# A change to a kernel

A Trainium2 kernel in raw Bass. Each change is traced through the code before it is run; then its result is given, and at the end why.

## The inputs

From the reference program:

~~~python
D_MODEL = 1024
BATCH = 1
SEQ = 128
DEPTH = 2
DEC_BATCH = 1
DEC_SEQ = 128
PAST_LEN = 128
GRID_W = 64
HEAD_DIM = 64
ROPE_THETA = 10000.0
ROPE_FREQS = HEAD_DIM // 4
Q_BLOCK = 128
RMS_EPS = 1e-6
N_EVEN = (DEPTH + 1) // 2
N_ODD = DEPTH // 2
A_Q_HEADS = 8
A_KV_HEADS = 2
A_GROUP = A_Q_HEADS // A_KV_HEADS
B_HEADS = 4
B_V_DIM = 2 * HEAD_DIM
A_Q_W = A_Q_HEADS * HEAD_DIM
A_KV_W = A_KV_HEADS * HEAD_DIM
B_QK_W = B_HEADS * 2 * HEAD_DIM
B_V_W = B_HEADS * B_V_DIM
AB_IN = A_Q_W + 2 * A_KV_W + 2 * B_QK_W + B_V_W
AB_OUT = A_Q_W + B_V_W
AB_SPLITS = (A_Q_W, A_Q_W + A_KV_W, A_Q_W + 2 * A_KV_W, A_Q_W + 2 * A_KV_W + B_QK_W,
             A_Q_W + 2 * A_KV_W + 2 * B_QK_W)
C_HEADS = 16
C_WIDTH = C_HEADS * HEAD_DIM
NA_ROWS = 8
NA_COLS = 16
N_EXPERTS = 16
N_GROUPS = 4
EXPERTS_PER_GROUP = N_EXPERTS // N_GROUPS
TOP_K = 2
D_EXPERT = 1024
kernel_name = 'hybrid_diffusion_prefix_step'
F32 = jnp.float32
~~~

The reference program's inputs, by name, type and shape:

~~~text
x_prompt: float32 [1, 128, 1024]
x_sample: float32 [1, 128, 1024]
cache_a_k: float32 [1, 1, 128, 2, 64]
cache_a_v: float32 [1, 1, 128, 2, 64]
cache_b_k: float32 [1, 1, 128, 4, 2, 64]
cache_b_v: float32 [1, 1, 128, 4, 128]
cache_c_k: float32 [1, 1, 128, 16, 64]
cache_c_v: float32 [1, 1, 128, 16, 64]
c: float32 [1, 1024]
c_ctx: float32 [1024]
w_mod: float32 [2, 1024, 6144]
b_mod: float32 [2, 6144]
norm_mix: float32 [2, 1024]
norm_ffn: float32 [2, 1024]
w_in_ab: float32 [1, 1024, 2304]
w_out_ab: float32 [1, 1024, 1024]
a_q_norm: float32 [1, 64]
a_k_norm: float32 [1, 64]
b_q_norm: float32 [1, 64]
b_k_norm: float32 [1, 64]
lam_q1: float32 [1, 64]
lam_k1: float32 [1, 64]
lam_q2: float32 [1, 64]
lam_k2: float32 [1, 64]
b_subln: float32 [1, 128]
w_in_c: float32 [1, 1024, 3072]
w_out_c: float32 [1, 1024, 1024]
c_q_norm: float32 [1, 64]
c_k_norm: float32 [1, 64]
c_rpb: float32 [1, 16, 15, 31]
w_router: float32 [1024, 16]
b_router: float32 [16]
w_gate: float32 [2, 16, 1024, 1024]
w_up: float32 [2, 16, 1024, 1024]
w_down: float32 [2, 16, 1024, 1024]
~~~

## The kernel

This version passes the check below. Parts that the changes do not touch are left out, as marked.

~~~python
import numpy as np
import concourse.bass as bass
from concourse import mybir
from contextlib import ExitStack
F32 = mybir.dt.float32
I32 = mybir.dt.int32
ALU = mybir.AluOpType
ACT = mybir.ActivationFunctionType
AX = mybir.AxisListType
D = 1024
P = 128
DC = D // P
TT = 2
LAYERS = 2
HD = 64
GRID_W = 64
# ... lines 17 to 21 left out
NE, NG, EG = 16, 4, 4
NA_COLS = 16
LAM_INIT = 0.2
MASKED = -1.0e30
UC = 512
SLOTS = 6
CAP = 64
ROUNDS_MAX = TT * P // CAP
PAIRS = NE // 2
# ... lines 31 to 36 stand in the diff
                  ("upper", P), ("ones", P), ("iota", CAP), ("selg", 8), ("rev8", P),
                  ("negrev", P), ("low4", 16), ("cos", HD), ("ssin", HD), ("thr", ROUNDS_MAX - 1),
# ... lines 39 to 41 left out
NCONST = _at
NFIRST = CONST["upper"][0]
def constants():
    c = np.zeros((P, NCONST), np.float32)
    def block(name):
        at, n = CONST[name]
        return c[:, at:at + n]
    row, lane = np.arange(P)[:, None], np.arange(P)[None, :]
    block("ident")[:] = row == lane
    block("upper")[:] = row < lane
# ... lines 52 to 58 left out
    block("rev8")[:] = (row == back[None, :]) / SCALE
    col = np.arange(P) % GRID_W
    first = np.clip(col - NA_COLS // 2, 0, GRID_W - NA_COLS)
    inside = (col[None, :] >= first[:, None]) & (col[None, :] < first[:, None] + NA_COLS)
# ... lines 63 to 79 left out
IN_UNITS = {l: -(-QKV_COLS[l] // UC) for l in QKV_COLS}
# ... lines 81 to 88 left out
FILL = {
    0: {"head": [("in", 4, 1), ("in", 0, 0), ("in", 1, 0)],
        "keys": [("in", 2, 0)],
        "scores": [("in", 3, 0)],
        0: [("in", 4, 0), ("mod", 0, 1, 0)],
        1: [("T", 0), ("mod", 0, 1, 1), ("mod", 0, 1, 2), ("mod", 0, 1, 3)],
        2: [("modT", 1), ("mod", 0, 2, 0), ("mod", 0, 2, 1)],
        3: [("gb", 0, 1), ("gb", 1, 1), ("mod", 0, 2, 2), ("oT", 1), ("mod", 0, 2, 3)],
# ... lines 97 to 100 left out
        (7,): [("mod", 1, 0, 0)],
        7: [("hT", 1, 1), ("wo", 0, 0), ("rt", 1), ("wo", 1, 0), ("mod", 1, 0, 1),
            ("hT", 1, 0), ("mod", 1, 0, 2), ("rt", 0), ("mod", 1, 0, 3), ("nextT",), ("pos",)]},
    1: {"head": [("in", 4, 1), ("in", 5, 1)],
        "keys": [("in", 0, 0), ("in", 1, 0)],
# ... lines 106 to 112 stand in the diff
        (6,): [("gb", 0, 0)],
        6: [("gb", 1, 0)],
        (7,): [("modT", 2)],
        7: [("hT", 1, 1), ("wo", 0, 0), ("wo", 1, 0), ("rt", 1), ("hT", 1, 0), ("rt", 0), ("pos",)]}}
def banks_of(l, item):
    kind, rest = item[0], item[1:]
    if kind == "mod":
# ... lines 120 to 131 left out
def dense_units(l):
    inputs, out = [("in", l, u) for u in range(IN_UNITS[l])], [("out", l, u) for u in range(2)]
# ... lines 134 to 140 stand in the diff
    return 2 if t == 1 and (l == 1 or b < 2) else 1
def squared_cols(l, u):
# ... lines 143 to 176 left out
def build(nc, a):
    ctx = ExitStack()
    with ctx:
        def sb(name, shape, dt=F32):
            return ctx.enter_context(nc.sbuf_tensor(name, shape, dt))
        def sem(name):
            return ctx.enter_context(nc.semaphore(name))
        ring = [sb(f"ring{i}", [P, DC, UC]) for i in range(SLOTS)]
        flat = [r[:, :, :].rearrange("p c n -> p (c n)") for r in ring]
        rows4 = [r.rearrange("p (c n) -> p c n", c=4) for r in flat]
        rows2 = [r.rearrange("p (c n) -> p c n", c=2) for r in flat]
        x = sb("x", [P, TT, D])
        hT = sb("hT", [P, DC, TT * P])
        work = sb("work", [P, 15360])
        const = sb("const", [P, NCONST])
# ... lines 192 to 201 left out
        early = sb("early", [P, UC])
# ... lines 203 to 229 left out
        def K(name):
            at, n = CONST[name]
            return const[:, at:at + n]
        lamv = early[:, 0:256].rearrange("p (i d) -> p i d", i=4)
        lamw = early[:, 256:384].rearrange("p (i d) -> p i d", i=2)
        subg = early[:, 384:512]
        qkv = [work[:, 3072 * t:3072 * (t + 1)] for t in range(TT)]
        cache = work[:, 6144:8192]
        QT = work[:, 8192:9216].rearrange("p (c q) -> p c q", c=8)
        KT = work[:, 9216:11264].rearrange("p (c k) -> p c k", c=8)
        PR = work[:, 11264:13312].rearrange("p (b h k) -> p b h k", b=2, h=4)
        PTs = work[:, 13312:15360].rearrange("p (b h q) -> p b h q", b=2, h=8)
        rot = work[:, 11264:13312]
        vecs, bvec = work[0:6, 13312:13312 + D], work[0:12, 13312 + D:13312 + 2 * D]
        bias = gbuf[:, :, :].rearrange("p c n -> p (c n)").rearrange("p (h k) -> p h k", h=16)
        def xn(kind, t):
            if kind:
                return tmp[:, :, :].rearrange("p u n -> p (u n)")
            return work[:, 11264 + D * t:11264 + D * (t + 1)]
        def oT(l, t, c, n=1):
            at = 3072 * t + P * c + (2304 - 4 * P if l == 0 and c >= 4 else 0)
            return work[:, at:at + n * P]
        ahead = [work[:, at:at + 4 * D].rearrange("p (c n) -> p c n", c=4) for at in (7168, 3072)]
        def kept_rows(e, c, j):
            if e == 0:
# ... lines 255 to 261 stand in the diff
        sg = work[:, 0:1024]
        hid = sg
        yd = work[:, 14080:15104]
        def htok(t):
            return work[:, 12288 - D * t:13312 - D * t]
        pick = work[:, 13312:13568].rearrange("p (t s) -> p t s", t=2)
        gpick = work[:, 13568:13824].rearrange("p (t s) -> p t s", t=2)
# ... lines 269 to 274 stand in the diff
        last_ld = [[sem(f"last_loaded{l}_{h}") for h in range(2)] for l in range(LAYERS)]
        ahead_ld = [[sem(f"ahead_loaded{l}_{e}") for e in range(2)] for l in range(LAYERS)]
        ld_first, ld_const, ld_vec, ld_gb, ld_small, ld_router = (
            sem(n) for n in ("ld_first_const", "ld_const", "ld_vec", "ld_gate_bias", "ld_small", "ld_router"))
        ld_x = [sem(f"ld_x{t}") for t in range(TT)]
        ld_cache = [sem(f"ld_cache{l}") for l in range(LAYERS)]
        ld_bias = sem("ld_bias")
        turns = sem("turns")
        out_kv = [sem(f"out_kv{l}") for l in range(LAYERS)]
        out_y = sem("out_y")
        cleared = sem("cleared")
        sig_ready, cond_ready, lam_dot, lam_exp, lam_ready = (
            sem(n) for n in ("sig_ready", "cond_ready", "lam_dot", "lam_exp", "lam_ready"))
        mod_used, mod_emptied, mod_ready, gates_taken = (
            sem(n) for n in ("mod_used", "mod_emptied", "mod_ready", "gates_taken"))
        power_asked, power_taken = sem("power_asked"), sem("power_taken")
        ssq_ready, xn_ready, x_ready = sem("ssq_ready"), sem("xn_ready"), sem("x_ready")
        copied, squares, normed, bias_masked = sem("qkv_copied"), sem("squares"), sem("qk_normed"), sem("bias_masked")
        max_ready, shared, o_ready = (sem(n) for n in ("max_ready", "probs_shared", "o_ready"))
        logit_max, mask_ready, rounds_ready = (sem(n) for n in ("logit_max", "mask_ready", "rounds_ready"))
        dve_step = sem("dve_step")
        M = [{n: sem(f"{n}{l}") for n in (
            "up_done", "picked", "gathered", "hg_ready", "sig_done", "hid_done", "scattered", "y_added",
            "gates_spread", "gates_ready", "kept_loaded0", "kept_loaded1", "gt_done", "gt_ready", "ht_done", "ht_ready", "yd0_ready", "yd1_ready", "gate_half", "up_half", "down_half", "gate_taken")} for l in range(LAYERS)]
        powers = {}
        for l in range(LAYERS):
            n = SQUARED[l] // HD
            powers["norm", l, 0, 1], powers["norm", l, 0, 0] = ss[:, 1:2], ss[:, 0:1]
# ... lines 303 to 305 left out
            powers["norm", l, 1, 1], powers["norm", l, 1, 0] = ss[:, 1:2], ss[:, 0:1]
# ... lines 307 to 314 left out
        for j in psum_jobs():
            if j is None:
                after_loop.update(range(k, k + 7))
            else:
                k += 1
        units = dense_units(0) + dense_units(1)
# ... lines 321 to 330 stand in the diff
            return projected.index(name) + 1
        def read_at(g):
            if units[g][0] == "mod":
                l, group, k = units[g][1:]
                return mod_used, 12 * l + 4 * group + k + 1
# ... lines 336 to 357 left out
        def _(sp):
            def load(g):
                u, slot = units[g], dense_slot(g)
                if u[0] == "mod":
                    l, group, k = u[1:]
                    src = a["w_mod"][l].rearrange("(p r) n -> p r n", r=8)[:, 2 * k:2 * k + 2, GC * group:GC * (group + 1)]
                    sp.dma_start(rows2[slot][:, :, :], src).then_inc(dense_ld[slot], 16)
                else:
                    sp.dma_start(ring[slot][:, :, 0:unit_cols(u)], unit_src(u)).then_inc(dense_ld[slot], 16)
            def experts(l):
                def load(k, at, to, loaded):
                    w, half = [(a["w_gate"], 0), (a["w_gate"], 1), (a["w_up"], 0), (a["w_up"], 1),
                               (a["w_down"], 0), (a["w_down"], 1)][k // 2]
                    flat_w = w[l].rearrange("e k n -> (e k n)")[bass.ds(at, D * D)]
# ... lines 372 to 381 stand in the diff
                        load_in_turn(k, at[k % 2], n * MOE_UNITS + (k + 1))
                def last_units(n):
                    at = [(2 * (PAIRS - 1) + e) * D * D for e in range(2)]
                    for k in range(MOE_UNITS - 2):
                        load_in_turn(k, at[k % 2], n * MOE_UNITS + (k + 1))
# ... lines 387 to 393 stand in the diff
                            cols = slice(2 * D * half, 2 * D * (half + 1))
                            sp.dma_start(flat[slot][:, cols], src[:, cols]).then_inc(last_ld[l][half], 16)
                def load_first(k):
                    slot = (MOE_AT[l] + k) % SLOTS
                    sp.wait_ge(*read_at((N0 if l == 0 else len(units)) - SLOTS + k))
                    load(k, (k % 2) * D * D, flat[slot], moe_ld[l][slot])
                def load_ahead(e):
                    load(SLOTS + e, e * D * D, ahead[e].rearrange("p c n -> p (c n)"), ahead_ld[l][e])
                def load_kept(e, c, j=None):
                    src = a["w_down"][l].rearrange("e k n -> (e k n)")[e * D * D:(e + 1) * D * D].rearrange("(h p r) -> h p r", h=2, p=P)[0]
                    for half in (0, 1) if j is None else (j,):
                        at = D * c + UC * half
                        sp.dma_start(kept_rows(e, c, half), src[:, at:at + UC]).then_inc(M[l][f"kept_loaded{e}"], 16)
# ... lines 407 to 410 left out
                sp.wait_ge(filled, fill(("S", l) + turn(l, TURNS - 1) + (1,)))
                load_ahead(0)
                load_kept(0, 3)
                sp.wait_ge(filled, fill(("wo", l, 1, 1)))
                load_ahead(1)
                sp.wait_ge(*emptied_by(("wo", l, 1, 1)))
                load_kept(1, 0)
                if l == 0:
                    sp.wait_ge(filled, fill(("oT", 0, 0)))
                load_kept(1, 3, 0)
                sp.wait_ge(filled, fill(last_value))
                sp.wait_ge(out_kv[l], 64 if l == 0 else 32)
                load_kept(0, 2)
                load_kept(0, 0)
                for k in range(free, SLOTS):
                    load_first(k)
                    if k == free + 1:
                        sp.wait_ge(filled, fill(("wo", l, 1, 0)))
                        load_kept(0, 1)
                        sp.wait_ge(*emptied_by(("wo", l, 1, 0)))
                        load_kept(1, 1)
                sp.wait_ge(filled, fill(("hT", l, 1, 0, 1)))
                load_kept(1, 2)
                sp.wait_ge(gates_taken, 2 * l + 2)
# ... lines 435 to 442 stand in the diff
                with sp.If(more > 0):
                    with sp.Fori(0, more) as r:
                        units_of(r * PAIRS + (PAIRS - 1), PAIRS - 1)
                        with sp.Fori(0, PAIRS - 1) as i:
                            units_of(r * PAIRS + i + PAIRS, i)
# ... lines 448 to 466 stand in the diff
            for g in range(N0, len(units)):
                if g < N0 + SLOTS:
                    sp.wait_ge(moe_used[0], more * (PAIRS * MOE_UNITS) + (PAIRS * MOE_UNITS + g - N0 + 1))
                else:
                    sp.wait_ge(*read_at(g - SLOTS))
                load(g)
            experts(1)
            for t, name in ((1, "y_sample"), (0, "y_prompt")):
                for u in range(2):
                    cols = slice(u * UC, (u + 1) * UC)
                    sp.wait_ge(x_ready, 4 * 3 + 2 * (1 - t) + u + 1)
                    sp.dma_start(a[name][:, cols], x[:, t, cols]).then_inc(out_y, 16)
            sp.wait_ge(out_y, 64)
        @block.gpsimd
        def _(pool):
            pool.memset(cond[:, :, :], 0.0).then_inc(cleared, 1)
            pool.memset(gates[:, :, :], 0.0).then_inc(cleared, 1)
            def power(*which):
                v = powers[which]
                pool.wait_ge(power_asked, list(powers).index(which) + 1)
# ... lines 487 to 500 stand in the diff
                src = src.rearrange("k h s d -> k (h s d)") if len(src.shape) == 4 else src.rearrange("k h d -> k (h d)")
                pool.dma_start(cache[:, at:at + src.shape[1]], src).then_inc(ld_cache[0], 16)
                at += src.shape[1]
            for l in range(LAYERS):
                for kind in range(2):
                    for u in range(2):
                        at, row = (2 + 3 * kind) * D + u * UC, 32 * (2 * kind + u) + 2
                        pool.dma_start(gates[row:row + 1, l, :], a["b_mod"][l:l + 1, at:at + UC]).then_inc(ld_gb, 16)
            pool.dma_start(wr[:, :, :], a["w_router"].rearrange("(p c) e -> p c e", p=P)).then_inc(ld_router, 16)
            pool.dma_start(br[:, :], a["b_router"].partition_broadcast(P)).then_inc(ld_router, 16)
            for l in range(LAYERS):
                if l == 1:
                    power("norm", 1, 0, 1)
                    power("norm", 1, 0, 0)
# ... lines 515 to 518 left out
                    for r in range(2):
                        for r2 in range(2):
                            src = bass.AP(rpb.tensor, rpb.offset + (r2 - r + 7) * 31 + 15 - 63, [[1, 64], [15 * 31, 16], [1, 64]])
                            pool.dma_start(bias[64 * r:64 * r + 64, :, 64 * r2:64 * r2 + 64], src).then_inc(ld_bias, 16)
                power("qk", l, 1)
                power("qk", l, 0)
# ... lines 525 to 532 left out
                if l == 0:
                    power("sub", 0, 1)
                    power("sub", 0, 0)
                power("norm", l, 1, 1)
                power("norm", l, 1, 0)
# ... lines 538 to 540 left out
        def _(pe):
# ... lines 542 to 546 left out
                    pe.wait_ge(*emptied_by(jobs[k - 7][0]))
                return bank_of(name)
# ... lines 549 to 555 stand in the diff
                for i, src in enumerate(parts):
# ... lines 557 to 566 stand in the diff
                            out, cols = sums_bank[rows, :], cols[:, UC * j:UC * (j + 1)]
                        else:
                            out = sums_bank[rows, :].rearrange("m (p c) -> m p c", c=4)
                            cols = cols[:, D * (j // 2):D * (j // 2 + 1)].rearrange("p (q c) -> p q c", c=8)[:, :, 4 * (j % 2):4 * (j % 2) + 4]
                        ins = pe.matmul(out, cond[:, 2 * k + r, :], cols, start=(k, r) == (0, 0), stop=(k, r) == (3, 1),
                                        tile_position=(0, 32 * j))
                ins.then_inc(mod_used, 1)
            def mod_transposed(l, group):
                pe.wait_ge(mod_emptied, 3 * l + group + 1)
                b = bank_free(("modT", l, group))
# ... lines 577 to 579 left out
            def norm(l, kind, t):
                pe.wait_ge(xn_ready, 4 * l + 2 * kind + 2 - t)
                for h in range(2):
                    transposes(("hT", l, kind, t, h), [channels(xn(kind, t), 4 * h + i) for i in range(4)])
            def project(l, u, t):
                w = ring[arrived(("in", l, u))]
# ... lines 586 to 598 left out
            def out_project(l, u, t):
                w = ring[arrived(("out", l, u))]
# ... lines 601 to 710 left out
            def meanwhile(l, point):
                job = {"in": project, "modT": mod_transposed, "gb": gate_rows, "wo": out_project, "rt": logits,
                       "oT": outputs_transposed, "hT": norm, "T": heads_transposed, "pos": positions}
                for item in FILL[l].get(point, []):
                    if item[0] == "mod":
                        mod(*item[1:])
                    elif item[0] == "nextT":
# ... lines 718 to 734 left out
            def experts(l):
                m = M[l]
                def gather(n, first=False):
                    pe.wait_ge(m["picked"], n + 1)
                    for h in range(2):
                        if not first:
# ... lines 741 to 747 left out
                def scatter(n):
                    for h in range(2):
                        pe.wait_ge(m[f"yd{h}_ready"], n)
                        for t in (1, 0):
# ... lines 752 to 770 stand in the diff
                        return (ahead[e] if kept else rows4[slots[e]])[:, c, j * UC:(j + 1) * UC]
                    pe.wait_ge(ready, 2 * n + 1 + h)
                    for j in range(2):
                        if (k, j) == (0, 1):
                            pe.wait_ge(ready, 2 * n + 2)
                        for c in range(4):
                            for e in range(2):
                                ins = pe.matmul(bank[banks[j]][64 * e:64 * e + 64, :], lhs[:, 4 * h + c, 64 * e:64 * e + 64],
# ... lines 779 to 792 stand in the diff
                        for j in range(2):
                            for c in range(2 * half, 2 * half + 2):
                                for e in range(2):
                                    ins = pe.matmul(bank[6 + j][64 * e:64 * e + 64, :], hidT[:, 4 + c, 64 * e:64 * e + 64],
                                                    rows4[slots[e]][:, c, j * UC:(j + 1) * UC],
                                                    start=False, stop=c == 3, tile_position=(0, 64 * e))
                                    if (j, c) == (1, 3):
                                        ins.then_inc(moe_used[l], 1)
# ... lines 801 to 821 left out
                before, behind = ([jobs[k][0] for k in range(last - 6, last + 1) if (bank_of(jobs[k][0]) is bank[1]) == first] for first in (True, False))
                pe.wait_ge(*emptied_by(before[0]))
# ... lines 824 to 833 stand in the diff
                    ins.then_inc(m["gt_done"], 1)
                    product(n, 2, (0, 1), hgT, m["hg_ready"], m["gate_half"])
                    pe.wait_ge(m["gt_ready"], n + 1)
                    if final:
                        pe.wait_ge(m["y_added"], 4 * n + 4)
                        expert_gate_rows(1)
                    product(n, 4, (2, 3), hgT, m["hg_ready"])
                    if final:
# ... lines 842 to 848 stand in the diff
                        gather(n + 1)
                    hidden_transposed(n, 1)
                    product(n, 8, (6, 7), hidT, m["ht_ready"])
                    if final:
                        last_product(n)
                    else:
                        product(n, 10, (6, 7), hidT, m["ht_ready"], m["down_half"])
                pe.sem_inc(m["scattered"], 4)
                gather(0, first=True)
# ... lines 858 to 866 stand in the diff
                return more
            pe.wait_ge(ld_first, 16)
            pe.wait_ge(ld_vec, 80)
            for name, rows in ((("vecT",), vecs), (("bT",), bvec)):
                n, b = rows.shape[0], bank_free(name)
# ... lines 872 to 875 left out
            for k in range(4):
# ... lines 877 to 882 stand in the diff
                norm(l, 0, 1)
                project(l, 0, 1)
                norm(l, 0, 0)
                for u in range(1, 4):
                    project(l, u, 1)
                attention(l)
# ... lines 889 to 894 stand in the diff
                if g:
                    act.wait_ge(filled, fill(("modT",) + divmod(g - 1, 3)))
                    act.wait_ge(gates_taken, 2 * l + max(group - 1, 0))
                act.activation(m4[:, :], sums_bank[:, :], ACT.Copy).then_inc(mod_emptied, 1)
            def norm(l, kind, t):
                done = 4 * (2 * l + kind)
                act.wait_ge(*((ld_x[t], 16) if done == 0 else (x_ready, done - 2 * t)))
                act.activation(xn(kind, t), x[:, t, :], ACT.Square, accum_out=ss[:, t:t + 1]).then_inc(ssq_ready, 1)
# ... lines 903 to 931 left out
            def heads_transposed(l, t):
                own = P * t
                for i in range(2 + K_JOBS[l, t]):
                    name = ("T", l, t, i)
                    act.wait_ge(filled, fill(name))
                    src = bank_of(name)[:, :].rearrange("p (c q) -> p c q", c=4)
# ... lines 938 to 952 left out
                    act.activation(dst, src, ACT.Copy).then_inc(emptied["act"], 1)
# ... lines 954 to 985 left out
            def meanwhile(l, point):
                for item in FILL[l].get(point, []):
                    if item[0] == "in" and engine_of[("qkv", l) + item[1:]] == "act" or item[0] == "in" and squared_cols(l, item[1]):
                        project(l, *item[1:])
                    elif item[0] == "mod" and item[3] == 3:
                        mod(*item[1:3])
                    elif item[0] in ("gb", "oT", "hT", "T"):
                        {"gb": spread_gate, "oT": outputs_transposed, "hT": modulate, "T": heads_transposed}[item[0]](l, *item[1:])
            def attention(l):
# ... lines 995 to 1000 left out
                for j in range(TURNS):
                    probs_transposed(l, j)
                    if j == 6:
                        norm(l, 1, 1)
# ... lines 1005 to 1009 left out
            def experts(l):
                m = M[l]
# ... lines 1012 to 1020 left out
                def sigmoid(n, h):
# ... lines 1022 to 1028 stand in the diff
                    act.activation(GT[:, :, :], bank[3][:, 0:2 * P].rearrange("p (t q) -> p t q", t=2),
                                   ACT.Copy).then_inc(m["gt_ready"], 1)
                    sigmoid(n, 0)
                    sigmoid(n, 1)
                    if final:
                        for i, (t, u) in enumerate(((1, 0), (1, 1), (0, 0), (0, 1))):
                            act.wait_ge(m["gates_spread"], i + 1)
                            act.activation(gbuf[:, 2 * t + u, :], bank[4 + 2 * t + u][:, :], ACT.Copy).then_inc(m["gates_ready"], 1)
                    hidden_transposed(n, 0)
# ... lines 1038 to 1060 stand in the diff
                    project(l, u, 1)
                if l == 0:
# ... lines 1063 to 1068 left out
                norm(l, 1, 0)
# ... lines 1070 to 1073 left out
                if l == 0:
                    mod(1, 0)
                experts(l)
        @block.vector
        def _(dve):
            steps = [0]
            def then(ins):
                steps[0] += 1
                ins.then_inc(dve_step, 1)
                dve.wait_ge(dve_step, steps[0])
# ... lines 1084 to 1088 left out
            def mod(l, group):
                name = ("modT", l, group)
                dve.wait_ge(filled, fill(name))
                columns = bank_of(name)[:, :].rearrange("p (c j s) -> p s j c", c=4, j=4)[:, 0:TT, :, :]
                shaped = [v for v in (2 * group, 2 * group + 1) if v not in (2, 5)]
                for v in shaped:
                    v4, j = v - v // 3, 2 * (v % 2)
                    ins = dve.tensor_tensor(modc[:, l, v4, :, :].rearrange("p t (j c) -> p t j c", j=2), columns[:, :, j:j + 2, :],
                                            bT[:, 48 * l + 8 * v:48 * l + 8 * v + 8].rearrange("p (j c) -> p j c", j=2).unsqueeze(1).to_broadcast([P, TT, 2, 4]),
                                            ALU.add)
                ins.then_inc(emptied["dve"], 1)
                for v in (2, 5):
                    if v // 2 == group:
                        for u in range(2):
                            j = 2 * (v % 2) + u
                            ins = dve.tensor_copy(gates[32 * j:32 * j + 2, l, :], m4[32 * j:32 * j + 2, :])
                        ins.then_inc(gates_taken, 1)
                if group != 1:
                    dve.wait_ge(*emptied_by(name))
                    dst, g0 = modc[:, l, 1 if group == 0 else 3, :, :], 16 + 8 * group + 8 * l
                    dve.scalar_tensor_tensor(out=dst, in0=dst, scalar=1.0, in1=vT[:, g0:g0 + 8].unsqueeze(1).to_broadcast([P, TT, DC]),
                                             op0=ALU.add, op1=ALU.mult).then_inc(mod_ready, 1)
            def norm_asked(l, kind, t):
                dve.wait_ge(ssq_ready, 2 * (2 * l + kind) + 2 - t)
                ask(("norm", l, kind, t), D)
            def normed_rows(l, kind, t):
                taken(("norm", l, kind, t))
                dve.tensor_scalar(xn(kind, t), x[:, t, :], ss[:, t:t + 1], None, ALU.mult).then_inc(xn_ready, 1)
# ... lines 1117 to 1267 left out
            def beaten(out, values, groups, width):
# ... lines 1269 to 1272 left out
                more = cmp[:, 0:n].rearrange("p (g i j) -> p g i j", i=width, j=width)
# ... lines 1274 to 1280 left out
            def router(l):
                flat = lambda v: v[:, :, :].rearrange("p t e -> p (t e)")
# ... lines 1283 to 1318 left out
                    ins = dve.tensor_tensor(table(slot_t, t), by_rounds(slot_of[:, t, :]), K("before").rearrange("p (r e) -> p r e", e=NE), ALU.add)
                then(ins)
            def count_rounds(l):
                then(dve.tensor_scalar(cmp[:, 0:ROUNDS_MAX - 1], K("thr"), cnt[:, 0:1], None, ALU.is_lt))
                then(dve.tensor_reduce(cnt[:, 1:2], cmp[:, 0:ROUNDS_MAX - 1], AX.X, ALU.add))
                dve.tensor_copy(rounds[:, :], cnt[:, 1:2]).then_inc(rounds_ready, 1)
                dve.wait_ge(rounds_ready, l + 1)
            def experts(l):
                m = M[l]
# ... lines 1328 to 1339 left out
                def hidden(n, h):
                    dve.wait_ge(m["gate_taken"], 2 * n + h + 1)
# ... lines 1342 to 1351 stand in the diff
                        for t in (1, 0):
                            dve.wait_ge(m["scattered"], 4 * n + (2 * h + 2 - t))
                            cols = slice(h * UC, (h + 1) * UC)
                            dve.tensor_tensor(y[:, t, cols], y[:, t, cols], bank[4 + 2 * t + h][:, :], ALU.add).then_inc(m["y_added"], 1)
                def add_earlier(n):
                    dve.wait_ge(m["y_added"], 4 * n + 4)
                    dve.wait_ge(m["gates_ready"], 4)
                    for u in range(2):
                        for t in range(TT):
                            cols = slice(u * UC, (u + 1) * UC)
                            then(dve.tensor_tensor(tmp[:, t, :], y[:, t, cols], gbuf[:, 2 * t + u, :], ALU.mult))
                            ins = dve.tensor_tensor(x[:, t, cols], x[:, t, cols], tmp[:, t, :], ALU.add)
                    then(ins)
                def add_last(n, u, t):
                    count, cols = 2 * (1 - t) + u + 1, slice(u * UC, (u + 1) * UC)
                    dve.wait_ge(m["scattered"], 4 * n + count)
                    dve.tensor_tensor(tmp[:, u, :], bank[4 + 2 * t + u][:, :], gbuf[:, 2 * t + u, :], ALU.mult).then_inc(m["y_added"], 1)
# ... lines 1369 to 1375 stand in the diff
                        one_hots(n + 1)
                    gated(n, 0)
# ... lines 1378 to 1395 stand in the diff
                add_last(end, 0, 1)
                add_last(end, 1, 1)
                add_last(end, 0, 0)
                if l == 0:
                    norm_asked(1, 0, 1)
                add_last(end, 1, 0)
                if l == 0:
                    normed_rows(1, 0, 1)
                    norm_asked(1, 0, 0)
                    normed_rows(1, 0, 0)
            for name, dst in ((("vecT",), vT), (("bT",), bT)):
                dve.wait_ge(filled, fill(name))
                dve.tensor_copy(dst[:, :].rearrange("p (r c) -> p c r", c=DC),
                                bank_of(name)[:, 0:dst.shape[1]].rearrange("p (c r) -> p c r", c=DC)).then_inc(emptied["dve"], 1)
            dve.wait_ge(sig_ready, 1)
            dve.wait_ge(cleared, 2)
            dve.tensor_tensor(cond[:, :, 0:2].rearrange("p c t -> p t c"), vT[:, 0:16].rearrange("p (t c) -> p t c", t=2),
# ... lines 1413 to 1423 stand in the diff
                    dve.wait_ge(ld_small, 16 * 11)
                    then(dve.tensor_tensor(lamw[:, :, :], lamv[:, 0:4:2, :], lamv[:, 1:4:2, :], ALU.mult))
                    dve.tensor_reduce(lam[:, 0:2], lamw[:, :, :], AX.X, ALU.add).then_inc(lam_dot, 1)
                    then(dve.tensor_scalar(subg[:, :], subg[:, :], 1.0 - LAM_INIT, None, ALU.mult))
# ... lines 1428 to 1431 left out
                if l == 0:
                    rotate()
                    dve.wait_ge(lam_exp, 1)
                    then(dve.tensor_tensor(lam[:, 0:1], lam[:, 3:4], lam[:, 2:3], ALU.subtract))
                    then(dve.tensor_scalar(lam[:, 0:1], lam[:, 0:1], -LAM_INIT, None, ALU.add))
# ... lines 1437 to 1444 left out
                norm_asked(l, 1, 0)
                normed_rows(l, 1, 0)
# ... lines 1447 to 1450 left out
_INS = ["x_prompt", "x_sample", "cache_a_k", "cache_a_v", "cache_b_k", "cache_b_v", "cache_c_k", "cache_c_v",
        "c", "c_ctx", "w_mod", "b_mod", "norm_mix", "norm_ffn", "w_in_ab", "w_out_ab", "a_q_norm", "a_k_norm",
# ... lines 1453 to 1458 left out
def kernel(**inputs):
# ... lines 1460 to 1463 left out
    for name in _INS:
        arr = np.ascontiguousarray(inputs[name])
        arrays["in_" + name] = arr
        aps[name] = nc.dram_tensor("in_" + name, arr.shape, mybir.dt.from_np(arr.dtype), kind="ExternalInput").ap()
    arrays["in_tables"] = constants()
    aps["tables"] = nc.dram_tensor("in_tables", (P, NCONST), F32, kind="ExternalInput").ap()
    for name, shape in _OUTS:
        flat = nc.dram_tensor("out_" + name, (P, int(np.prod(shape)) // P), F32, kind="ExternalOutput").ap()
# ... lines 1472 to 1475 left out
~~~

## The check

Each version is built for the chip and then run in the instruction-level simulator with its race detector on. The run must end, and the outputs must be finite and agree with the reference within bounds. A version can fail by a data race, a semaphore race, a deadlock, NaN or inf, wrong values, a read of memory that it has not written, or a refusal by the build. The simulator fills memory that was never written with NaN and refuses most reads of bytes that still belong to an earlier tile.

## Change 1, to the kernel above

~~~diff
--- before.py
+++ after.py
@@ -31,6 +31,7 @@
 MOE_UNITS = 12
 GC = 4 * UC
 AHEAD = 4
+OUTSIDE = AHEAD + 2
 CONST = {}
 _at = 0
 for _name, _n in (("ident", P), ("mhalf", HD),
@@ -106,7 +107,7 @@
         "scores": [("in", 2, 0), ("in", 3, 0)],
         0: [("in", 4, 0)],
         1: [("T", 0), ("in", 5, 0)],
-        2: [("mod", 1, 1, 0), ("mod", 1, 1, 1)],
+        2: [("mod", 1, 1, 1)],
         3: [("mod", 1, 1, 2), ("mod", 1, 1, 3)],
         4: [("modT", 1), ("mod", 1, 2, 0), ("mod", 1, 2, 1), ("gb", 0, 1), ("gb", 1, 1), ("wo", 0, 1)],
         5: [("mod", 1, 2, 2), ("mod", 1, 2, 3), ("wo", 1, 1)],
@@ -134,7 +135,7 @@
     shifts, scales = ([("mod", l, g, k) for k in range(4)] for g in (1, 2))
     if l == 0:
         return [("mod", 0, 0, k) for k in range(4)] + inputs + shifts + scales + out + [("mod", 1, 0, k) for k in range(4)]
-    return inputs + shifts + scales[0:2] + out + scales[2:4]
+    return shifts[0:1] + inputs + shifts[1:4] + scales[0:2] + out + scales[2:4]
 EMPTIED_BY = {"vecT": "dve", "bT": "dve", "modT": "dve", "T": "act", "S": "act", "PT": "act",
               "O": "dve", "oT": "act", "gb": "act", "wo": "dve", "hk": "act", "rt": "act", "pos": "dve"}
 def pt_jobs(l, t, b):
@@ -255,7 +256,7 @@
                 at = (1024, 2048, 14080, 0)[c] + UC * j
                 return spare[:, UC * j:UC * (j + 1)] if c == 3 else work[:, at:at + UC]
             return (gbuf[:, 2 + j, :], gbuf[:, j, :], tmp[:, j, :], (early, m4)[j][:, :])[c]
-        y = work[:, 3072:5120].rearrange("p (t d) -> p t d", t=2)
+        y = work[:, 1024:3072].rearrange("p (t d) -> p t d", t=2)
         hT_flat = hT[:, :, :].rearrange("p c n -> p (c n)")
         hgT = hT_flat[:, 0:1024].rearrange("p (c s) -> p c s", c=8)
         hidT = hT_flat[:, 1024:2048].rearrange("p (c s) -> p c s", c=8)
@@ -269,6 +270,7 @@
         GT = work[:, 13824:14080].rearrange("p (t q) -> p t q", t=2)
         filled = sem("bank_filled")
         emptied = {"act": sem("bank_emptied_act"), "dve": sem("bank_emptied_dve")}
+        last_mod = [sem(f"last_first_mod_loaded{r}") for r in range(2)]
         dense_ld = [sem(f"dense_loaded{i}") for i in range(SLOTS)]
         moe_used = [sem(f"moe_used{l}") for l in range(LAYERS)]
         moe_ld = [[sem(f"moe_loaded{l}_{i}") for i in range(SLOTS)] for l in range(LAYERS)]
@@ -321,10 +323,18 @@
         N0 = len(dense_units(0))
         unit_no = {u: i for i, u in enumerate(units)}
         def dense_slot(g):
-            return (g if g < N0 else g - AHEAD) % SLOTS
+            return (g if g < N0 else g - OUTSIDE) % SLOTS
         MOE_AT = [N0 % SLOTS, dense_slot(len(units))]
         projected = [("qkv", l, u, t) for l in range(LAYERS)
                      for name, _ in jobs if name[0:2] == ("qkv", l) for u, t in [name[2:]] if squared_cols(l, u)]
+        def ring_turn(n, k):
+            if n == 0:
+                return k if k < SLOTS else None if k < SLOTS + AHEAD else k - AHEAD
+            return MOE_UNITS - AHEAD + k if k < 4 else None if k < 6 else MOE_UNITS - OUTSIDE + k
+        def used(n, k):
+            if isinstance(n, int):
+                return SLOTS + OUTSIDE + ring_turn(n, k) + 1
+            return n * MOE_UNITS + (SLOTS + k + 1)
         def fill(name):
             return number[name] + 1
         def squares_of(name):
@@ -372,10 +382,15 @@
                     order = "(h p r) -> h p r" if k >= 8 else "(p h r) -> h p r"
                     sp.dma_start(to, flat_w.rearrange(order, h=2, p=P)[half]).then_inc(loaded, 16)
                 def load_in_turn(k, at, wait):
-                    slot = (MOE_AT[l] - AHEAD + k) % SLOTS
+                    slot = (MOE_AT[l] - OUTSIDE + k) % SLOTS
                     sp.wait_ge(moe_used[l], wait)
                     sp.sem_inc(turns, 1)
                     load(k, at, flat[slot], moe_ld[l][slot])
+                def load_early(n, k):
+                    o = ring_turn(n, k)
+                    slot = (MOE_AT[l] + o) % SLOTS
+                    sp.wait_ge(moe_used[l], OUTSIDE + o + 1)
+                    load(k, (2 * n + k % 2) * D * D, flat[slot], moe_ld[l][slot])
                 def units_of(n, i):
                     at = [sp.snap(i * (2 * D * D) + e * D * D) for e in range(2)]
                     for k in range(MOE_UNITS):
@@ -387,7 +402,7 @@
                     for half in range(2):
                         for e in range(2):
                             k = MOE_UNITS - 2 + e
-                            slot = (MOE_AT[l] - AHEAD + k) % SLOTS
+                            slot = (MOE_AT[l] - OUTSIDE + k) % SLOTS
                             src = a["w_down"][l].rearrange("e k n -> (e k n)")[at[e]:at[e] + D * D].rearrange("(h p r) -> h p r", h=2, p=P)[1]
                             if half == 0:
                                 sp.wait_ge(moe_used[l], n * MOE_UNITS + (k + 1))
@@ -435,8 +450,14 @@
                 sp.wait_ge(filled, fill(("modT", 1, 2 * l)))
                 load_kept(1, 3, 1)
                 for k in range(SLOTS + AHEAD, MOE_UNITS):
-                    load_in_turn(k, (k % 2) * D * D, k + 1 - AHEAD)
-                with sp.Fori(1, PAIRS - 1) as i:
+                    load_early(0, k)
+                for k in range(MOE_UNITS):
+                    if ring_turn(1, k) is None:
+                        sp.wait_ge(M[l]["up_done"], 1)
+                        load(k, (2 + k % 2) * D * D, ahead[k % 2].rearrange("p c n -> p (c n)"), ahead_ld[l][k % 2])
+                    else:
+                        load_early(1, k)
+                with sp.Fori(2, PAIRS - 1) as i:
                     units_of(i, i)
                 sp.wait_ge(rounds_ready, l + 1)
                 more = sp.value_load(rounds[0:1, 0:1], min_val=0, max_val=ROUNDS_MAX - 1)
@@ -448,19 +469,18 @@
                 sp.nop()
                 last_units(more * PAIRS + (PAIRS - 1))
                 return more
-            sp.dma_start(const[:, 0:NFIRST], a["tables"][:, 0:NFIRST]).then_inc(ld_first, 16)
-            for row, src in ((0, a["c_ctx"]), (1, a["c"]), (2, a["norm_mix"]), (4, a["norm_ffn"])):
-                n = 2 if row >= 2 else 1
-                src = src.rearrange("(r p) -> r p", p=D) if len(src.shape) == 1 else src
-                sp.dma_start(vecs[row:row + n, :], src).then_inc(ld_vec, 16)
-            sp.dma_start(bvec, a["b_mod"].rearrange("l (r p) -> (l r) p", p=D)).then_inc(ld_vec, 16)
             for g in range(N0):
                 if g >= SLOTS:
                     sp.wait_ge(*read_at(g - SLOTS))
+                if g == 3:
+                    sp.dma_start(x[:, 1, :], a["x_sample"][0]).then_inc(ld_x[1], 16)
+                    for r in range(2):
+                        src = a["w_mod"][0].rearrange("(p r) n -> p r n", r=8)[:, 6 + r, 0:GC]
+                        sp.dma_start(rows2[g][:, r, :], src).then_inc(last_mod[r], 16)
+                    continue
                 load(g)
-                if g == 1:
-                    for t, name in ((1, "x_sample"), (0, "x_prompt")):
-                        sp.dma_start(x[:, t, :], a[name][0]).then_inc(ld_x[t], 16)
+                if g == 4:
+                    sp.dma_start(x[:, 0, :], a["x_prompt"][0]).then_inc(ld_x[0], 16)
                 if g == SLOTS - 1:
                     sp.dma_start(const[:, NFIRST:], a["tables"][:, NFIRST:]).then_inc(ld_const, 16)
             more = experts(0)
@@ -487,14 +507,14 @@
                 pool.tensor_tensor(v, v, K("mhalf")[:, 0:v.shape[1]], ALU.pow).then_inc(power_taken, 1)
             pool.wait_ge(ld_first, 16)
             power("norm", 0, 0, 1)
-            power("norm", 0, 0, 0)
             pool.wait_ge(cleared, 2)
-            pool.wait_ge(dense_ld[3], 16)
+            pool.wait_ge(last_mod[0], 16)
             for i, name in enumerate(("a_q_norm", "a_k_norm", "b_q_norm", "b_k_norm", "c_q_norm", "c_k_norm")):
                 pool.dma_start(gain[:, i, :], a[name][0].partition_broadcast(P)).then_inc(ld_small, 16)
             pool.dma_start(subg[:, :], a["b_subln"][0].partition_broadcast(P)).then_inc(ld_small, 16)
             for i, name in enumerate(("lam_q1", "lam_k1", "lam_q2", "lam_k2")):
                 pool.dma_start(lamv[:, i, :], a[name][0].partition_broadcast(P)).then_inc(ld_small, 16)
+            power("norm", 0, 0, 0)
             at = 0
             for name in ("cache_a_k", "cache_a_v", "cache_b_k", "cache_b_v"):
                 src = a[name][0, 0]
@@ -549,7 +569,7 @@
             def arrived(u):
                 g = unit_no[u]
                 slot = dense_slot(g)
-                pe.wait_ge(dense_ld[slot], 16 * len([h for h in range(g + 1) if dense_slot(h) == slot]))
+                pe.wait_ge(dense_ld[slot], 16 * len([h for h in range(g + 1) if dense_slot(h) == slot and h != 3]))
                 return slot
             def transposes(name, parts):
                 b = bank_free(name)
@@ -557,10 +577,13 @@
                     ins = pe.transpose(b[:, i * P:(i + 1) * P], src, K("ident"))
                 ins.then_inc(filled, 1)
             def mod(l, group, k):
-                w = rows2[arrived(("mod", l, group, k))]
+                halves = (l, group, k) == (0, 0, 3)
+                w = rows2[3 if halves else arrived(("mod", l, group, k))]
                 if k == 0 and 3 * l + group:
                     pe.wait_ge(mod_emptied, 3 * l + group)
                 for r in range(2):
+                    if halves:
+                        pe.wait_ge(last_mod[r], 16)
                     for j in range(4):
                         rows, cols = slice(32 * j, 32 * j + 32), w[:, r, :]
                         if 2 * group + j // 2 in (2, 5):
@@ -752,19 +775,19 @@
                             pe.matmul(bank[4 + 2 * t + h][:, :], GT[:, t, :], yd[:, h * UC:(h + 1) * UC],
                                       start=True, stop=True).then_inc(m["scattered"], 1)
                 def product(n, k, banks, lhs, ready, half_done=None):
-                    first = isinstance(n, int)
-                    kept = first and SLOTS <= k < SLOTS + AHEAD
-                    apart = first and k == SLOTS + 2
-                    at = MOE_AT[l] if first and k < SLOTS else MOE_AT[l] - AHEAD
-                    slots = [(at + k + e) % SLOTS for e in range(2)]
+                    early = isinstance(n, int)
+                    turn_of = ring_turn(n, k) if early else k - OUTSIDE
+                    kept = turn_of is None
+                    apart = kept and (n, k) == (0, SLOTS + 2)
+                    slots = [0, 0] if kept else [(MOE_AT[l] + turn_of + e) % SLOTS for e in range(2)]
                     h = k // 2 % 2
                     for e in range(2):
                         if apart:
                             pe.wait_ge(m[f"kept_loaded{e}"], 128)
                         elif kept:
-                            pe.wait_ge(ahead_ld[l][e], 16)
+                            pe.wait_ge(ahead_ld[l][e], 16 * (n + 1))
                         else:
-                            pe.wait_ge(moe_ld[l][slots[e]], 32 * n + 16 * (1 + (k if first and k < SLOTS else k - AHEAD) // SLOTS))
+                            pe.wait_ge(moe_ld[l][slots[e]], (0 if early else 32 * n) + 16 * (1 + turn_of // SLOTS))
                     def weights(e, c, j):
                         if apart:
                             return kept_rows(e, c, j)
@@ -779,14 +802,14 @@
                                                 weights(e, c, j),
                                                 start=(h, c) == (0, 0), stop=(h, c) == (1, 3), tile_position=(0, 64 * e))
                                 if (j, c) == (1, 3) and not kept:
-                                    ins.then_inc(moe_used[l], 1 + AHEAD if first and (k, e) == (SLOTS - AHEAD, 0) else 1)
-                        if first and (k, j) == (SLOTS, 1):
+                                    ins.then_inc(moe_used[l], 1)
+                        if early and (n, k, j) == (0, SLOTS, 1):
                             ins.then_inc(m["up_done"], 1)
                         if half_done and j == 0:
                             ins.then_inc(half_done, 1)
                 def last_product(n):
                     k = MOE_UNITS - 2
-                    slots = [(MOE_AT[l] - AHEAD + k + e) % SLOTS for e in range(2)]
+                    slots = [(MOE_AT[l] - OUTSIDE + k + e) % SLOTS for e in range(2)]
                     pe.wait_ge(m["ht_ready"], 2 * n + 2)
                     for half in range(2):
                         pe.wait_ge(last_ld[l][half], 32)
@@ -824,10 +847,10 @@
                 for t in range(TT):
                     for h in range(2):
                         pe.wait_ge(*emptied_by(("hk", l, t, h)))
-                pe.sem_inc(moe_used[l], SLOTS)
+                pe.sem_inc(moe_used[l], SLOTS + OUTSIDE)
                 def pair(n, final=False):
                     product(n, 0, (0, 1), hgT, m["hg_ready"])
-                    if not isinstance(n, int):
+                    if not (isinstance(n, int) and n == 0):
                         scatter(n)
                     for t in range(TT):
                         ins = pe.transpose(bank[3][:, t * P:(t + 1) * P], gpick[:, t, :], K("ident"))
@@ -842,7 +865,7 @@
                         expert_gate_rows(0)
                         pe.wait_ge(m["gates_ready"], 4)
                     product(n, 6, (2, 3), hgT, m["hg_ready"], m["up_half"])
-                    if not isinstance(n, int):
+                    if not (isinstance(n, int) and n == 0):
                         pe.wait_ge(m["y_added"], 4 * n + 4)
                     hidden_transposed(n, 0)
                     if not final:
@@ -858,9 +881,10 @@
                 for name in behind:
                     pe.wait_ge(*emptied_by(name))
                 pair(0)
+                pair(1)
                 pe.wait_ge(rounds_ready, l + 1)
                 more = pe.value_load(rounds[0:1, 0:1], min_val=0, max_val=ROUNDS_MAX - 1)
-                with pe.Fori(1, more * PAIRS + (PAIRS - 1)) as n:
+                with pe.Fori(2, more * PAIRS + (PAIRS - 1)) as n:
                     pair(n)
                 pair(more * PAIRS + (PAIRS - 1), final=True)
                 last_scatter(more * PAIRS + PAIRS)
@@ -877,6 +901,7 @@
                 mod(0, 0, k)
             for l in range(LAYERS):
                 if l == 1:
+                    mod(1, 1, 0)
                     pe.wait_ge(M[0]["y_added"], more * (4 * PAIRS) + (4 * PAIRS + 4))
                 else:
                     mod_transposed(0, 0)
@@ -889,6 +914,12 @@
                 more = experts(l)
         @block.scalar
         def _(act):
+            for row, src in ((0, a["c_ctx"]), (1, a["c"]), (2, a["norm_mix"]), (4, a["norm_ffn"])):
+                n = 2 if row >= 2 else 1
+                src = src.rearrange("(r p) -> r p", p=D) if len(src.shape) == 1 else src
+                act.dma_start(vecs[row:row + n, :], src).then_inc(ld_vec, 16)
+            act.dma_start(bvec, a["b_mod"].rearrange("l (r p) -> (l r) p", p=D)).then_inc(ld_vec, 16)
+            act.dma_start(const[:, 0:NFIRST], a["tables"][:, 0:NFIRST]).then_inc(ld_first, 16)
             def mod(l, group):
                 g = 3 * l + group
                 act.wait_ge(mod_used, 4 * g + 4)
@@ -1022,7 +1053,7 @@
                     if h == 0:
                         act.wait_ge(m["gate_half"], n + 1)
                     else:
-                        act.wait_ge(moe_used[l], n * MOE_UNITS + (SLOTS + 4) + (AHEAD if isinstance(n, int) else 0))
+                        act.wait_ge(moe_used[l], used(n, 3))
                     act.activation(sg[:, h * UC:(h + 1) * UC], bank[h][:, :], ACT.Sigmoid).then_inc(m["sig_done"], 1)
                 def pair(n, final=False):
                     act.wait_ge(m["gt_done"], n + 1)
@@ -1038,23 +1069,27 @@
                     if not final:
                         gathered(n + 1)
                     hidden_transposed(n, 1)
-                    act.wait_ge(moe_used[l], n * MOE_UNITS + (SLOTS + 12))
+                    act.wait_ge(moe_used[l], used(n, 11))
                     act.activation(yd[:, UC:2 * UC], bank[7][:, :], ACT.Copy).then_inc(m["yd1_ready"], 1)
                 gathered(0)
                 pair(0)
+                pair(1)
                 act.wait_ge(rounds_ready, l + 1)
                 more = act.value_load(rounds[0:1, 0:1], min_val=0, max_val=ROUNDS_MAX - 1)
-                with act.Fori(1, more * PAIRS + (PAIRS - 1)) as n:
+                with act.Fori(2, more * PAIRS + (PAIRS - 1)) as n:
                     pair(n)
                 pair(more * PAIRS + (PAIRS - 1), final=True)
             act.wait_ge(*emptied_by(("vecT",)))
             act.activation(sig[:, :], vT[:, 0:16], ACT.Sigmoid).then_inc(sig_ready, 1)
             for l in range(LAYERS):
                 norm(l, 0, 1)
-                norm(l, 0, 0)
                 if l == 0:
                     mod(0, 0)
+                else:
+                    norm(l, 0, 0)
                 modulate(l, 0, 1)
+                if l == 0:
+                    norm(0, 0, 0)
                 project(l, 0, 1)
                 modulate(l, 0, 0)
                 for u in range(1, 4):
@@ -1342,10 +1377,10 @@
                     half = slice(h * UC, (h + 1) * UC)
                     if h == 0:
                         dve.wait_ge(m["up_half"], n + 1)
-                    elif isinstance(n, int):
+                    elif isinstance(n, int) and n == 0:
                         dve.wait_ge(m["up_done"], 1)
                     else:
-                        dve.wait_ge(moe_used[l], n * MOE_UNITS + (SLOTS + 8))
+                        dve.wait_ge(moe_used[l], used(n, 7))
                     dve.tensor_tensor(hid[:, half], hid[:, half], bank[2 + h][:, :], ALU.mult).then_inc(m["hid_done"], 1)
                 def add_scattered(n):
                     for h in range(2):
@@ -1369,7 +1404,7 @@
                     dve.wait_ge(m["y_added"], 4 * n + count)
                     dve.tensor_tensor(x[:, t, cols], x[:, t, cols], tmp[:, u, :], ALU.add).then_inc(x_ready, 1)
                 def pair(n, final=False):
-                    if not isinstance(n, int):
+                    if not (isinstance(n, int) and n == 0):
                         add_scattered(n)
                     dve.wait_ge(m["gt_done"], n + 1)
                     if not final:
@@ -1378,18 +1413,19 @@
                     gated(n, 1)
                     hidden(n, 0)
                     hidden(n, 1)
-                    if isinstance(n, int):
-                        dve.memset(work[:, 3072:5120], 0.0)
                     if final:
                         add_earlier(n)
                     dve.wait_ge(m["down_half"], n + 1)
                     dve.tensor_copy(yd[:, 0:UC], bank[6][:, :]).then_inc(m["yd0_ready"], 1)
+                    if isinstance(n, int) and n == 0:
+                        dve.memset(work[:, 1024:3072], 0.0)
                 dve.sem_inc(m["y_added"], 4)
                 one_hots(0)
                 count_rounds(l)
                 pair(0)
+                pair(1)
                 more = dve.value_load(rounds[0:1, 0:1], min_val=0, max_val=ROUNDS_MAX - 1)
-                with dve.Fori(1, more * PAIRS + (PAIRS - 1)) as n:
+                with dve.Fori(2, more * PAIRS + (PAIRS - 1)) as n:
                     pair(n)
                 pair(more * PAIRS + (PAIRS - 1), final=True)
                 end = more * PAIRS + PAIRS
@@ -1413,11 +1449,13 @@
                               sig[:, :].rearrange("p (t c) -> p t c", t=2), ALU.mult).then_inc(cond_ready, 1)
             for l in range(LAYERS):
                 if l == 0:
-                    for t in (1, 0):
-                        norm_asked(0, 0, t)
-                        normed_rows(0, 0, t)
+                    norm_asked(0, 0, 1)
+                    normed_rows(0, 0, 1)
                     mod(0, 0)
                 modulate(l, 0, 1)
+                if l == 0:
+                    norm_asked(0, 0, 0)
+                    normed_rows(0, 0, 0)
                 project(l, 0, 1)
                 modulate(l, 0, 0)
                 if l == 0:
~~~

### Trace

1. The diff in order.
 - `OUTSIDE = 6`; `("mod",1,1,0)` leaves FILL and becomes the first dense unit of layer 1.
 - `y` moves from work 3072:5120 to 1024:3072.
 - `last_mod[2]` is new, `dense_slot` shifts by 6, and `ring_turn` and `used` are new.
 - SP: `load_early`, a reload of `ahead` for pair 1, loops from 2, the first loads moved to the ACT queue, and unit 3 split over `last_mod`.
 - Pool: the power order and the wait on `last_mod[0]` change.
 - PE: `arrived` skips unit 3, `mod` waits per half, `product` has new turns, `moe_used` starts at 12, `pair(1)` is unrolled, and `mod(1,1,0)` comes at layer 1's start.
 - ACT: DMAs at the start, `used(...)` waits, a new norm order.
 - DVE: `used(n,7)`, the `y` memset moved behind the `yd` copy and kept to pair 0, `pair(1)`, a new norm order.

2. Ring turns. `ring_turn(0,k)` gives 0..5 for k 0..5, None for 6..9, and 6, 7 for k 10, 11. `ring_turn(1,k)` gives 8..11 for k 0..3, None for 4, 5, and 12..17 for k 6..11. Pairs 0 and 1 therefore use 18 turns of 24 units. Pair 2 with k=0 is turn 18 = 24 - 6, which agrees with `k - OUTSIDE` plus 12n. Is a slot overwritten early? Turn o replaces turn o-6, whose completion brings `moe_used` to 12 + (o-6) + 1 = o+7; `load_early` waits for `OUTSIDE + o + 1` = o+7. In the loop at n=2, k=0, the wait is 24+1 = 25 = 18+7. The counts match.

3. Arrival values. In the loop at n=2, k=0: `32*2 + 16*(1 + (-6+0)//6)` = 64 + 16*0 = 64. Turn 18 is the fourth use of its slot, and 4*16 = 64. For pair 1, k=6: turn 12 waits 16*3 = 48, its third use. The last pair (n=7, k=9) has turn 87: the wait is 224 + 16*(1+0) = 240 and 16*(1+87//6) = 240. Good.

4. Readers of `moe_used`. `used(0,3)` = 16, reached after turn 3. `used(1,7)` = 12+13+1 = 26, after turn 13. At n=2, k=3: 24+10 = 34 = 12+21+1. Layer 1's dense loads wait 97..102 with no extra rounds; the total is 12 + 96 - 6 = 102. This closes.

5. `ahead` reload. It waits `up_done >= 1`, which is raised on the last matmul of `product(0, 6)`, the only pair-0 reader of `ahead`, since k=8 is `apart` and reads `kept_rows`. Pair 1's product at k=4 waits `16*(n+1)` = 32. `ahead[1]` covers 3072:7168, the old place of `y`, so `y` had to leave. No overlap with 1024:3072.

6. New `y` bytes. `kept_rows(0, 0)` and `kept_rows(0, 1)` hold 1024:2048 and 2048:3072, read by `product(0, 8)`. Does the memset destroy them? DVE first waits `down_half >= 1`, raised by a matmul of `product(0, 10)`, which PE issues after product 8; the Trainium skill page on TensorE says matmuls complete in program order. `sg` ends at 1024. The WAR is closed.

7. Order of the memset against the first reader of `y`. Previously the sequence was memset, wait `down_half`, `dve.tensor_copy(yd...)` with `.then_inc(m["yd0_ready"], 1)`. The later copy's increment came behind the memset on the same FIFO engine; PE's `scatter` waits `yd0_ready` and raises `scattered`, and DVE waits on that. Now the lines read:
 `dve.tensor_copy(yd[:, 0:UC], bank[6][:, :]).then_inc(m["yd0_ready"], 1)`
 `dve.memset(work[:, 1024:3072], 0.0)`.
 The memset has no `then_inc`, and the only increment near it belongs to the instruction in front.

8. What does DVE issue next? `pair(0)` ends, `pair(1)` begins, and since n=1 the condition `not (isinstance(n, int) and n == 0)` holds, so `add_scattered(1)` is first. Its first trip is h=0, t=1: `dve.wait_ge(m["scattered"], 4*1 + 1)`, then `tensor_tensor(y[:, 1, 0:512], y[:, 1, 0:512], bank[6], ADD)`, reading work 2048:2560. No `then`, `dve_step` wait or other instruction stands between.

9. Could `scattered >= 5` imply that the memset is complete? PE first adds 4 by `sem_inc`; the fifth comes from `scatter(1)`, whose matmul waits `yd0_ready >= 1`. That one increment comes from the copy before the memset. PE's other waits before it are `gate_half`-style chains of pair 0 and `hg_ready` for `product(1,0)`. `hg_ready` depends on the gather for pair 1 from `one_hots(1)`, issued within pair 0 before `gated`, ahead of the memset. ACT's `yd1_ready` depends on `used(0,11)`, a PE count. None follows the memset.

10. Does program order on VectorE suffice? The Trainium skill page on VectorE states that the DRAIN does not make a same-engine read-after-write safe, and that a consecutive reader saw the tail of the writer's data stale unless a semaphore intervened. The kernel's own `then` helper waits on `dve_step` for precisely such pairs, and `add_earlier` waits `y_added` before reading `y`. The new RAW (and WAW) on `y` is unordered.

11. Later pairs: `add_scattered(2)` follows PE's wait `y_added >= 4n+4` in pair 1, which leads to `scattered`, so only the first addition round is exposed.

12. Start-up changes. Unit 3 is loaded as two column rows with `last_mod[0]` and `last_mod[1]`; PE waits on each half separately before its matmuls, and `arrived` drops h=3 from slot 3's count, which agrees with SP's `continue`. ACT issues `vecs`, `bvec` and the first constants under `ld_vec` (5*16 = 80) and `ld_first` 16, unchanged for PE.

13. Norm order. DVE, ACT and Pool all take sample first, and prompt after `modulate(0,0,1)`. Pool's `power("norm",0,0,0)` stands behind waits on `cleared` and `last_mod[0]`, which SP feeds without it. No cycle appears among the printed lines.

14. `mod(1,1,0)` on PE waits `mod_emptied >= 4`, raised by ACT's `mod(1, 0)` before `experts(0)`. Its unit is the first of layer 1, and SP waits `moe_used[0]` 97 before loading it. The bank of `sums_bank` is in lines left out.

15. Weighing: the ring, counts and buffer moves hold. The moved memset leaves `y`'s zeroing unordered with the first addition in `add_scattered(1)`, on every schedule and in both layers. Values may well come out right in the simulator's timing, but the race detector should report two accesses to work 2048:2560 that nothing orders.

Verdict before the run: it fails with a data race (chance of passing: 7 in 100).

### Result

The version failed with a data race.

~~~text
RaceCondition: Single-core race (core 0)
READ(work) without proper synchronization with prior op WRITE(work) which is DVE instruction #229, but this READ is only synchronized with DVE instructions through #228.
Prior Instruction I-4860 : DVE Memset out=[dt.float32@work_set+1024:[[15360, 128], [1, 2048]]] mode=Const constant=0 
Current Instruction I-4862 : DVE TensorTensor wait:S[scattered0]>=5 out=[dt.float32@work_set+2048:[[15360, 128], [1, 512]]] in=[dt.float32@work_set+2048:[[15360, 128], [1, 512]], dt.float32@bank6_set:[[512, 128], [1, 512]]] op=AluOpType.add  update:S[y_added0]++1
~~~

## Trying a fix

Steps 7 to 10 found it: the memset is DVE #229, `scattered0 >= 5` covers DVE only through #228, the `yd` copy, and the read is work 2048:2560. The memset needs its own completion wait; `then` supplies that and keeps the copy first.

~~~diff
--- before.py
+++ after.py
@@ -1419,5 +1419,5 @@
                     dve.tensor_copy(yd[:, 0:UC], bank[6][:, :]).then_inc(m["yd0_ready"], 1)
                     if isinstance(n, int) and n == 0:
-                        dve.memset(work[:, 1024:3072], 0.0)
+                        then(dve.memset(work[:, 1024:3072], 0.0))
                 dve.sem_inc(m["y_added"], 4)
                 one_hots(0)
~~~

The memset now raises `dve_step`, and DVE waits for that count before `add_scattered(1)`, so both the read and the write of `y` follow the zeroing. The branch is traced once per layer outside the `Fori` loops, so the Python count stays in step. The wait needs only the memset's own increment and nothing from PE, so no cycle arises. The remaining risk is a hidden fault around `sums_bank` at `mod(1, 1, 0)` or the left-out cache loads over `ahead`; passing is still likelier. Chance of passing: 80 in 100.

The patched version passed the check.

The run confirms that `then` closes the race; the patched version was not run on a chip. It cures the fault: a real completion wait now stands before the first addition, and the `yd` copy stays first. The forecast's fear for `ahead` guessed at left-out cache loads; the check found no fault there or around `sums_bank`.

## Why change 1 failed

The deciding rule is that a write by VectorE must be known complete, by a wait or an explicit drain, before its bytes are read or written again, even on the same engine: a compute instruction's increment proves its own instruction and the compute in front of it on its engine, never one behind. For a read by the next op, the first half is in the Trainium skill's page on VectorE, and the message counts by the same rule. Before the change the memset stood in front of the `yd` copy, so the copy's increment covered it on the way through PE's scatter.

Whether a chip would be harmed is open. The skill page measured stale reads of a tile's tail by the very next op, but the first add does not read the last columns before 3072, and it also waits for PE's scatter, though that wait does not cover the memset. Not run.

The trace in hindsight. The forecast was right, by the true cause. Steps 7 to 9 decided it, and the recounted turns and waits hold (16, 26, 34, 48, 64, 240, 102).

Step 9 is false in one detail that does not change its conclusion: it puts `gate_half` among PE's waits, but PE's `product` raises `gate_half` and ACT waits for it.

Step 10 is false in "unless a semaphore intervened": the skill page lists three remedies, a semaphore, one intervening DVE op, or forced strict ordering. It also leaves out that the first add does not read the measured tail.

The patched version passed with the same ring turns, `ahead` reload, norm order and `last_mod` loads, so the check found no fault in them. Step 14 left the bank of `sums_bank` to omitted lines.

To carry over. When a write without its own increment is moved behind the instruction whose increment used to cover it, trace the next reader's wait back to the exact instruction that raises it, even when writer and reader share VectorE.
